# A change to a kernel

A Trainium2 kernel in Tile. Each change is traced through the code before it is run; then its result is given, and at the end why.

## The inputs

From the reference program:

~~~python
D_MODEL = 1024
BATCH = 1
SEQ = 1024
DEPTH = 1
DEC_BATCH = 1
DEC_SEQ = 512
PAST_LEN = 128
HEAD_DIM = 64
GW = D_MODEL // 4
N_HEADS = GW // HEAD_DIM
MLA_Q_RANK = D_MODEL // 4
MLA_KV_RANK = D_MODEL // 8
MLA_NOPE_DIM = HEAD_DIM
MLA_ROPE_DIM = HEAD_DIM // 2
MLA_V_DIM = HEAD_DIM
ROPE_BASE = 10000.0
ATTN_BLOCK = 128
GRID_W = 64
NA_KH_MAX = 8
NA_KW = 16
NA_QROWS = 2
NA_QCOL = 16
NA_KCOL = 32
HG_CHUNK = 32
RW_W_RANK = 64
RW_A_RANK = 64
RW_G_RANK = 128
RW_DECAY_SCALE = math.exp(-0.5)
RW_GN_EPS = 64e-5
N_EXPERTS = 16
D_EXPERT = 512
CAPACITY = 2
D_PLE = 256
ALPHA = (2 * DEPTH) ** 0.25
BETA = (8 * DEPTH) ** -0.25
A_COLS = MLA_Q_RANK + MLA_KV_RANK + MLA_ROPE_DIM
B_COLS = 3 * GW
C_COLS = 5 * GW
D_COLS = 3 * GW + 2 * RW_W_RANK + 2 * RW_A_RANK + RW_G_RANK
D_IN = A_COLS + B_COLS + C_COLS + D_COLS
F32 = jnp.float32
kernel_name = 'hybrid_bidir_mla_natten_hgrn2_rwkv7_ecmoe_encoder'
~~~

The reference program's inputs, by name, type and shape:

~~~text
x_prompt: float32 [1, 1024, 1024]
x_sample: float32 [1, 512, 1024]
p_prompt: float32 [1, 1, 1024, 256]
p_sample: float32 [1, 1, 512, 256]
w_in: float32 [1, 1024, 3616]
mla_gq: float32 [1, 256]
mla_gkv: float32 [1, 128]
mla_wuq: float32 [1, 256, 384]
mla_wuk: float32 [1, 128, 256]
mla_wuv: float32 [1, 128, 256]
na_bias: float32 [1, 4, 15, 31]
hg_lb: float32 [1, 2, 256]
hg_gnorm: float32 [1, 256]
rw_mu: float32 [1, 2, 1152]
rw_w0: float32 [1, 2, 256]
rw_w_up: float32 [1, 2, 64, 256]
rw_a0: float32 [1, 2, 256]
rw_a_up: float32 [1, 2, 64, 256]
rw_g_up: float32 [1, 128, 256]
rw_kk: float32 [1, 256]
rw_ka: float32 [1, 256]
rw_rk: float32 [1, 256]
rw_ln_w: float32 [1, 256]
rw_ln_b: float32 [1, 256]
w_out: float32 [1, 1024, 1024]
ln1_g: float32 [1, 1024]
ln1_b: float32 [1, 1024]
moe_router: float32 [1, 1024, 16]
moe_w1: float32 [1, 16, 1024, 512]
moe_w3: float32 [1, 16, 1024, 512]
moe_w2: float32 [1, 16, 512, 1024]
ln2_g: float32 [1, 1024]
ln2_b: float32 [1, 1024]
ple_gate: float32 [1, 1024, 1024]
ple_proj: float32 [1, 256, 1024]
~~~

## The kernel

This version passes the check below. Parts that the changes do not touch are left out, as marked.

~~~python
import math
import numpy as np
import concourse.bass as bass
import concourse.tile as tile
from concourse import mybir
from concourse.masks import make_identity
F32 = mybir.dt.float32
F32R = mybir.dt.float32r
I32 = mybir.dt.int32
U32 = mybir.dt.uint32
F16 = mybir.dt.float16
U8 = mybir.dt.uint8
# ... lines 13 to 15 left out
PSUM = bass.MemoryType.PSUM
NP_, NS_ = 1024, 512
T = NP_ + NS_
D = 1024
KT = D // 128
ALPHA = 2.0 ** 0.25
KAPPA = math.exp(-0.5)
NEG = -1.0e30
G = 2
GRAIN = 2
MAN = True
OPRIO = 2
D_SPAN = 660.0
C_LOAD = 6.0
# ... lines 30 to 36 stand in the diff
AHEAD = 1
UP = (3, 3, 6, 30)
SUM = 2.0
POST = (10, 4)
PIN = 3
PINN = 14
RT = (1.5, 2.5)
D_LAT = (1.2, 1.2, 1.8)
EXP_LN = 6
HG_LEVELS = (1, 2, 4, 8)
RQ = (("p", 0, NP_), ("s", NP_, NS_))
class Ctx:
    pass
class Sched:
# ... lines 51 to 55 left out
    def add(self, gen, prio, delay=0.0, pace=None, end=None):
        self.streams.append([prio, self.t + delay, gen, pace, end])
    def run(self):
        while self.streams:
# ... lines 60 to 70 left out
            except StopIteration:
                self.streams.remove(best)
# ... lines 73 to 75 left out
def mm(nc, out, lhsT, rhs, start, stop, share=1.0):
    n = 1
    for s in rhs.shape[1:]:
        n *= s
    dt = rhs.dtype
    SCHED[0].charge(max(n * (1.68 if dt == F32 else 0.42 if n >= 192 or dt != F32R else 1.68), 27.0) * share * 1e-3)
    return nc.tensor.matmul(out, lhsT, rhs, start=start, stop=stop, skip_group_check=True)
# ... lines 83 to 92 left out
def split(nc, hi, lo, src, eng_lo):
    nc.scalar.copy(hi, src)
    eng_lo.tensor_tensor(lo, src, hi.bitcast(F32), op=ALU.subtract)
def parts(nc, pool, x, eng, bufs):
    h, l = (pool.tile(list(x.shape), F32R, name="part" + p, bufs=bufs) for p in "hl")
# ... lines 98 to 128 left out
class Join:
    def __init__(self, S, then):
        self.S, self.n, self.then, self.done = S, 1, then, False
    def add(self, gen, delay, prio=0):
        self.n += 1
        self.S.add(gen, prio, delay, end=self.leave)
    def leave(self):
        self.n -= 1
        if not self.n:
            self.done = True
            self.then()
class Proj:
    def __init__(self, c):
        nc, tc, I = c.nc, c.tc, c.I
        self.c = c
        self.pxs = tc.alloc_tile_pool(name="pxs", bufs=1)
        self.pw = tc.alloc_tile_pool(name="pw", bufs=2)
        self.po = tc.alloc_tile_pool(name="po", bufs=2)
        self.pxp = tc.alloc_tile_pool(name="pxp", bufs=1)
        self.pz = tc.alloc_tile_pool(name="pz", bufs=1)
        c.dx = tc.alloc_tile_pool(name="dx", bufs=1, space=PSUM)
        c.nd = 0
        self.pp = [tc.alloc_tile_pool(name=f"pp1{i}", bufs=n, space=PSUM) for i, n in enumerate((3, 2))]
# ... lines 152 to 155 left out
        self.first = [self.load_w(6, nc.vector)]
# ... lines 157 to 162 left out
        st = self.pz.tile([128, T], F32, name="zr")[:, 0:1024].rearrange("p (j n) -> p j n", j=2)
# ... lines 164 to 169 left out
        return self.pz.tile([128, T], F32, name="zD", bufs=6)
    def load_w(self, i, eng=None):
        nc = self.c.nc
        st = self.pw.tile([128, KT, 128], F32, name="wst", bufs=1)
# ... lines 174 to 181 left out
    def bank(self):
        self.nb += 1
        pp = self.pp[1] if len(self.pp) > 1 and self.nb % 5 < 2 else self.pp[0]
        return pp.tile([128, 512], F32, name="ps1")
    def three(self, ps, w, k, b, ncol=128):
# ... lines 187 to 189 left out
        ops = [(wh, xh), (wh, xl)] + ([(wl, xh)] if wl is not None else [])
# ... lines 191 to 217 left out
        ps = self.ppS.tile([128, 512], F32, name="pss")
# ... lines 219 to 223 left out
        ps = self.ppS.tile([128, 512], F32, name="pss")
# ... lines 225 to 227 left out
    def zo(self):
        return self.po.tile([128, 512], F32, name="zo")
    def up(self, src, j):
        c, nc = self.c, self.c.nc
        for sl in BLOCKS:
# ... lines 233 to 249 left out
        for hp in range(2):
# ... lines 251 to 264 left out
        for sl in BLOCKS:
# ... lines 266 to 277 left out
        for sl in BLOCKS:
# ... lines 279 to 283 left out
    def group_D(self):
        c, nc = self.c, self.c.nc
        join = Join(c.S, self.start_D)
        banks = [self.bank() for _ in range(5)] + [c.dx.tile([128, 512], F32, name="d")]
        pair = [banks[0:3], banks[3:6]]
        for w, ps in zip(self.first, pair):
# ... lines 290 to 298 left out
        def tile_(i):
            out = []
            yield from self.project(i, out)
            self.z = self.shifted(i, out)
# ... lines 303 to 306 left out
        for hp in range(2):
# ... lines 308 to 324 left out
    def turn(self, o, j, sl):
        c, nc = self.c, self.c.nc
        pv = self.bank().rearrange("p (a b) -> p a b", b=128)
# ... lines 328 to 333 left out
    def rest(self, blocks, then):
        c, nc = self.c, self.c.nc
        join = Join(c.S, then)
        for i in range(9, 29):
# ... lines 338 to 340 left out
            def done(b, sl, ps):
                o = self.zo()
                if i < 17:
                    j = i - 9
                    if j < 2:
                        nc.scalar.copy(o, ps)
# ... lines 347 to 358 left out
                elif i < 25:
                    nc.scalar.copy(o, ps)
                    join.add(self.turn(o, i - 21, sl), 1.5)
                else:
                    nc.scalar.copy(o[:ncol], ps[:ncol])
                    nc.sync.dma_start(c.zA[i - 25, 0:ncol, sl], o[:ncol])
            yield from self.project(i, [], ncol, done, blocks)
        join.leave()
        while not join.done:
            yield 0.5
    def finish_p(self):
        self.pp.pop().release()
        self.pxp.release()
        self.c.start_C()
    def finish_s(self):
        for p in (self.pp[0], self.c.dx, self.po, self.pw, self.pxs):
            p.release()
        self.c.dx = None
        self.c.after_P1()
def rwkv_streams(c, hp, pool, tmp, bank, st):
    nc = c.nc
    tile_ = lambda nm, shape, dt=F32: pool.tile([128] + shape, dt, name=f"{nm}{hp}")
    dbl = lambda nm, shape: pool.tile([128] + shape, F32, name=f"{nm}{hp}", bufs=2)
    heads = [(h, slice(h * 64, h * 64 + 64), slice(64 - h * 64, 128 - h * 64)) for h in range(2)]
    W = G * 64
    tok = lambda dd, i: (i if dd == 0 else G - 1 - i) * 64
    v3 = lambda ap: ap.rearrange("p d (n t) -> p d n t", t=64)
    idb, id16 = (x[:, None, None, :].to_broadcast([128, 2, G, 64]) for x in (c.id64, c.id16))
    units = [(dd, i, h, hs, vs) for dd in range(2) for i in range(G) for h, hs, vs in heads]
    lat = lambda us: us * c.dlat
    half = lambda: bank()[:, 0:2 * W].rearrange("p (d n t) -> p d n t", d=2, n=G)
    mI = lambda li, b: c.maskI[:, li, b:b + 2, None, :].to_broadcast([128, 2, G, 64])
    groups = [(nm, base, n // W, gi) for nm, base, n in RQ for gi in range(n // W)]
    def prep(nm, base, ng, gi):
        t0s = (base + gi * W, base + (ng - 1 - gi) * W)
        zz = tmp.tile([128, 2, 3, W], F32, name="zz")
        sa = tmp.tile([128, 2, 2, W], F32, name="sa")
        v_ = tile_("v", [2, W])
        for dd in range(2):
            ts_ = slice(t0s[dd], t0s[dd] + W)
            nc.sync.dma_start(sa[:, dd], c.dS[dd][hp][:, :, ts_])
            nc.sync.dma_start(zz[:, dd], c.dR[hp][:, 0:3, ts_])
            nc.sync.dma_start(v_[:, dd], c.dR[hp][:, 3, ts_])
        r_, k_, kk = (zz[:, :, j, :] for j in range(3))
        s, a = sa[:, :, 0, :], sa[:, :, 1, :]
        cu = tmp.tile([128, 2, 2, W], F32, name="cu")
        nc.vector.tensor_tensor_scan(cu[:, 0, 0], c.rst, s[:, 0], 0.0, op0=ALU.mult, op1=ALU.add)
        nc.vector.tensor_tensor_scan(cu[:, 0, 1, ::-1], c.rst, s[:, 1, ::-1], 0.0,
                                     op0=ALU.mult, op1=ALU.add)
        nc.vector.tensor_tensor(cu[:, 1], cu[:, 0], s, op=ALU.subtract)
        ee = tmp.tile([128, 3, 2, W], F32, name="ee")
        nc.scalar.activation(ee[:, 0:2], cu, AF.Exp, scale=-KAPPA)
        nc.scalar.activation(ee[:, 2], cu[:, 0], AF.Exp, scale=KAPPA)
        KR = pool.tile([128, 2, G, 2, 64], F32, name=f"KR{hp}", bufs=2)
        nc.vector.tensor_tensor(KR[:, :, :, 0, :], v3(kk), v3(ee[:, 1]), op=ALU.mult)
        nc.gpsimd.tensor_tensor(KR[:, :, :, 1, :], v3(r_), v3(ee[:, 0]), op=ALU.mult)
        WL = pool.tile([128, 2, G], F32, name=f"WL{hp}", bufs=2)
        nc.vector.tensor_copy(WL[:, 0], v3(ee[:, 0])[:, 0, :, 63])
        for i in range(G):
            nc.vector.tensor_copy(WL[:, 1, i:i + 1], v3(ee[:, 0])[:, 1, G - 1 - i, 0:1])
        KA = tile_("KA", [2, G, 3, 64])
        t1 = tmp.tile([128, 2, 2, W], F32, name="cu")
        nc.gpsimd.tensor_tensor(t1[:, 0], kk, a, op=ALU.mult)
        nc.vector.tensor_scalar(t1[:, 1], a, c.vecD[:, 1, hp:hp + 1], c.vecD[:, 5, hp:hp + 1],
                                op0=ALU.mult, op1=ALU.add)
        nc.vector.tensor_tensor(t1[:, 1], t1[:, 1], k_, op=ALU.mult)
        nc.vector.tensor_tensor(KA[:, :, :, 0, :], v3(t1[:, 0]), v3(ee[:, 2]), op=ALU.mult)
        nc.gpsimd.tensor_tensor(KA[:, :, :, 1, :], v3(t1[:, 1]), v3(ee[:, 2]), op=ALU.mult)
        nc.scalar.copy(KA[:, :, :, 2, :], KA[:, :, :, 0, :])
        return t0s, v_, KR, WL, KA
    def post(b, place=0):
        sl = slice(b * 256, (b + 1) * 256)
        if place == 0:
            zz = tmp.tile([128, 4, 256], F32, name="pz")
            zz, gg = zz[:, 0:2], zz[:, 2:4]
        else:
            zz, gg = (tmp.tile([128, n // W, W], F32, name=nm).rearrange("p a w -> p (a w)")[:, 0:512]
                      .rearrange("p (a t) -> p a t", a=2)
                      for nm, n in ((("zz", 6 * W), ("ee", 6 * W)) if place == 1 else (("sa", 4 * W), ("cu", 4 * W))))
        for dd in range(2):
            nc.sync.dma_start(zz[:, dd], c.dO[dd][hp][:, sl])
        nc.sync.dma_start(gg, c.dG[hp][:, :, sl])
        o, sq = zz[:, 0], zz[:, 1]
        def mean(x):
            ps = bank()[:, 0:256]
            mm(nc, ps, c.bmean, x, True, True)
            return ps
        nc.vector.tensor_tensor(o, o, sq, op=ALU.add)
        yield lat(POST[0])
        ps = mean(o)
        nc.vector.scalar_tensor_tensor(o, ps, -1.0, o, op0=ALU.mult, op1=ALU.add)
        nc.gpsimd.tensor_tensor(sq, o, o, op=ALU.mult)
        yield lat(POST[1])
        ps = mean(sq)
        exp_and_ln(c)
        nc.scalar.activation(sq, ps, AF.Ln, bias=c.eps[:, 0:1])
        nc.scalar.activation(sq, sq, AF.Exp, scale=-0.5)
        nc.vector.tensor_tensor(o, o, sq, op=ALU.mult)
        nc.vector.tensor_scalar(o, o, c.vecD[:, 3, hp:hp + 1], c.vecD[:, 4, hp:hp + 1], op0=ALU.mult, op1=ALU.add)
        for x, op in enumerate((ALU.add, ALU.mult)):
# ... lines 459 to 472 stand in the diff
        for g in range(len(groups)):
            while st.scanned < g - 1:
# ... lines 475 to 487 stand in the diff
            with in_order(c):
                for dd, i, h, hs, vs in units:
                    j = tok(dd, i) // 64
                    mm(nc, two[h][:, dd, i, :], KA[hs, dd, j, h:h + 2, :], KR[hs, dd, j, :, :], True, True, 0.5)
            for h, hs, vs in heads:
                ps = two[h]
                for o, A in ((0, AK), (64, AR)):
                    nc.vector.tensor_tensor(A[:, :, h], ps[:, :, :, o:o + 64],
                                            c.maskA[:, :, h, None, o:o + 64].to_broadcast([128, 2, G, 64]), op=ALU.mult)
                nc.scalar.copy(Mh[hs], AK[hs, :, h])
            yield lat(2.6)
            def values():
                ps = half()
                for dd in range(2):
                    for i in range(G):
                        for h, hs, vs in heads:
                            o = tok(dd, i)
                            mm(nc, ps[vs, dd, i, :], v_[hs, dd, o:o + 64], c.ident[hs, hs], True, True, 0.5)
                nc.scalar.copy(VU[64:128, 0], ps[64:128])
                nc.vector.tensor_copy(VU[0:64, 1], ps[0:64])
            def keys():
                two = [half() for h in range(2)]
                with in_order(c):
                    for dd, i, h, hs, vs in units:
                        tp(nc, two[h][:, dd, i, :], KA[hs, dd, tok(dd, i) // 64, h:h + 2, :], c.ident[hs, hs], 0.3)
                for h in range(2):
                    nc.scalar.copy(KTt[:, :, h], two[h])
            def from_values():
                ps = half()
                for dd, i, h, hs, vs in units:
                    mm(nc, ps[hs, dd, i, :], AK[vs, dd, h, i, :], VU[vs, h, dd, i, :], True, True, 0.5)
                nc.scalar.copy(NV, ps)
            ps = half()
            for dd, i, h, hs, vs in units:
                mm(nc, ps[hs, dd, i, :], Mh[hs, dd, i, :], c.id16[hs], True, True)
            nc.vector.copy_predicated(X, mI(0, 0), ps)
# ... lines 524 to 570 stand in the diff
                yield 0.3
            t0s, KR, WL, AR, KTt, VU, NV, XT = ready.pop(0)
            if gi == 0:
                S = pool.tile([128, 2, 64], F32, name=f"S{hp}", bufs=2)
                nc.vector.memset(S, 0.0)
            og = tile_("og", [2, W])
            for i in range(G):
                ps = bank()[:, 0:128].rearrange("p (d t) -> p d t", d=2)
                for dd in range(2):
                    for h, hs, vs in heads:
                        mm(nc, ps[hs, dd, :], KR[hs, dd, tok(dd, i) // 64, 0, :], S[hs, dd, :], True, True, 0.5)
                R = tile_("R", [2, 64])
                nc.vector.tensor_tensor(R, ps, NV[:, :, i, :], op=ALU.add)
                SW = tile_("Sw", [2, 64])
                nc.gpsimd.tensor_tensor(SW, S, WL[:, :, i:i + 1].to_broadcast([128, 2, 64]), op=ALU.mult)
                yield lat(1.4)
                ps = bank()[:, 0:128].rearrange("p (d t) -> p d t", d=2)
                for dd in range(2):
                    for h, hs, vs in heads:
                        mm(nc, ps[hs, dd, :], XT[hs, dd, i, :], R[hs, dd, :], True, True, 0.5)
                nc.vector.tensor_scalar(VU[0:64, 0, :, i, :], ps[0:64], -1.0, None, op0=ALU.mult)
                nc.scalar.activation(VU[64:128, 1, :, i, :], ps[64:128], AF.Copy, scale=-1.0)
                yield lat(1.5)
                ps = bank()[:, 0:256].rearrange("p (x d t) -> p x d t", x=2, d=2)
                for dd in range(2):
                    for h, hs, vs in heads:
                        mm(nc, ps[hs, 0, dd, :], KTt[:, dd, h, i, :], VU[:, h, dd, i, :], True, True, 0.5)
                with in_order(c):
                    for dd in range(2):
                        for h, hs, vs in heads:
                            mm(nc, ps[hs, 1, dd, :], VU[:, h, dd, i, :], AR[:, dd, h, i, :], dd == 0, False, 0.5)
                    for dd in range(2):
                        for h, hs, vs in heads:
                            mm(nc, ps[hs, 1, dd, :], S[hs, dd, :], KR[hs, dd, tok(dd, i) // 64, 1, :], False, True, 0.5)
                S1 = pool.tile([128, 2, 64], F32, name=f"S{hp}", bufs=2)
                for dd in range(2):
                    nc.vector.scalar_tensor_tensor(S1[:, dd], ps[:, 0, dd], WL[:, dd, i:i + 1], SW[:, dd],
                                                   op0=ALU.mult, op1=ALU.add)
                S = S1
                for dd in range(2):
                    o = tok(dd, i)
                    nc.scalar.copy(og[:, dd, o:o + 64], ps[:, 1, dd])
                yield lat(1.5)
            for dd in range(2):
                nc.sync.dma_start(c.dO[dd][hp][:, t0s[dd]:t0s[dd] + W], og[:, dd])
            st.scanned = g + 1
            st.frac = (g + 1) / len(groups)
            for b in range(base // 256, base // 256 + ng // 2):
                if max(b * 2 + 2 - base // W, ng - b * 2 + base // W) == gi + 1:
                    if g + 1 < len(groups):
                        c.posts.append(post(b))
                    else:
                        c.scans.n += 1
                        c.S.add(post(b, (c.last + 1) % 3), PRI_P, 0.0, end=c.scans.leave)
                        c.last += 1
# ... lines 626 to 632 stand in the diff
    z = pool.tile([128, 3, 512], F32, name="zc")
    for j, row in enumerate((hp, 2 + hp, 4 + hp)):
        nc.sync.dma_start(z[:, j, :], c.zC[row, :, sl])
    q = z[:, 0, :]
    Q = pool.tile([128, 2, 512], F32, name="Qc", bufs=2)
    K = pool.tile([128, 2, 512], F32, name="Kc")
    nc.vector.tensor_scalar(K, z[:, 1:3, :], -1.0, 1.0, op0=ALU.mult, op1=ALU.add)
    nc.vector.tensor_tensor(Q, z[:, 1:3, :], q[:, None, :].to_broadcast([128, 2, 512]), op=ALU.mult)
    heads = [(j, slice(j * 64, j * 64 + 64)) for j in range(2)]
# ... lines 642 to 644 left out
    bank = lambda: pp.tile([128, 4, 128], F32, name="mmC")
    tiles = [(i, slice(i * 128, (i + 1) * 128)) for i in range(4)]
    def both(QC, KC):
        two = [bank() for j in range(2)]
# ... lines 649 to 653 left out
    def combine(w, KC):
        QC = pool.tile([128, 512], F32, name="QC", bufs=2)
        v = lambda ap: ap.rearrange("p (n two w) -> p n two w", two=2, w=w)
        nc.scalar.copy(v(QC)[:, :, 1, :], v(Q[:, 0, :])[:, :, 1, :])
        nc.gpsimd.tensor_copy(v(QC)[:, :, 0, :], v(Q[:, 1, :])[:, :, 0, :])
        nc.scalar.copy(v(KC)[:, :, 0, :], v(K[:, 0, :])[:, :, 0, :])
# ... lines 660 to 666 left out
        for dd in range(2):
# ... lines 668 to 676 left out
    for j, ps in enumerate(both(q, KZ[0])):
        nc.scalar.copy(att[:, :, j, :], ps)
    yield 1.0
    ops = combine(1, KZ[1])
    yield 2
    for w in (1, 2, 4, 8):
        nxt = None
        Fp = double(w, Fp)
        nxt = combine(2 * w, KZ[w.bit_length() % 2 ^ 1])
        for j, ps in enumerate(both(*ops)):
            nc.vector.copy_predicated(att[:, :, j, :], c.maskH[:, HG_LEVELS.index(w), None, :]
                                      .to_broadcast([128, 4, 128]), ps)
        yield 3.5
        ops = nxt
    Fp = double(16, Fp)
    ups = both(*ops)
    yield 0.5
    for i, tl in tiles:
        for g0 in range(0, 128, 64):
            a, b = (slice(i * 128 + g0 + x, i * 128 + g0 + x + 32) for x in (0, 32))
# ... lines 697 to 704 left out
        for j, hs in heads:
            mm(nc, ups[j][0:64, i, 64:128], K[hs, 0, a], Q[hs, 0, b], True, True, 0.3)
            mm(nc, ups[j][64:128, i, 0:64], K[hs, 1, b], Q[hs, 1, a], True, True, 0.3)
    for j, hs in heads:
# ... lines 709 to 712 left out
    KTt = pool.tile([128, 4, 2, 128], F32, name="KTc", bufs=2)
    for dd in range(2):
        ps = bank()
# ... lines 716 to 720 left out
def hgrn_stream(c, pool, pp):
    nc = c.nc
    KZ = [pool.tile([128, 512], F32, name=f"KZ{b}") for b in range(2)]
    for nm, base, n in RQ:
# ... lines 725 to 727 left out
        for hp in range(2):
            V = pool.tile([128, 8, 128], F32, name="Vc")
# ... lines 730 to 734 left out
            S = [pool.tile([128, 8, 64], F32, name=f"Sc{dd}") for dd in range(2)]
            for a in range(nt - 1):
                ps = pp.tile([128, 4, 128], F32, name="mmC")[:, 0:2, 0:64]
                for dd in range(2):
                    i = a if dd == 0 else nt - 1 - a
                    Q, KTt, att, Fp = parts[i // 4]
# ... lines 741 to 752 left out
            for b in range(n // 512):
                Q, KTt, att, Fp = parts[b]
# ... lines 755 to 761 left out
                both = [(a, b * 4 + a, j) for a in range(4) for j in range(2)]
# ... lines 763 to 785 left out
def attend(c, pool, units, bank):
    nc = c.nc
    def scores(u, j, n, nb, w):
# ... lines 789 to 791 left out
        for o in range(nb):
            sl = slice(o * w, (o + 1) * w)
            ps = bank("sc")[:, 0:w]
            ops = u.qk(j, sl)
# ... lines 796 to 806 left out
        st = u.st
# ... lines 808 to 822 left out
    def values(v):
        po = bank("pt")
# ... lines 825 to 840 left out
    units, one, two, due = iter(units), None, None, 0.0
    while True:
        u = next(units, None)
        if not (u or one or two):
            return
        if u:
            if u.delay:
                yield u.delay
            n = u.nk * 128
# ... lines 850 to 852 left out
            u.st = pool.tile([128, 10, 2], F32, name="st", bufs=4)
# ... lines 854 to 857 left out
        if one:
            yield max(due - c.S.t, 0.0)
            turn(one, 0)
            yield 0
        if u:
            scores(u, 1, n, nb, w)
            weights(u, n, nb, w)
            due = c.S.t + (n * 3.4e-3 + 0.9 if u.bias is None else n * 2.2e-3 + 0.6)
# ... lines 866 to 870 left out
def outputs(c, pool, row, base, bufs):
    ot = [None]
    def put(x, t, view, po):
        if x == 0:
            ot[0] = pool.tile([128, 512], F32, name="ob", bufs=bufs)
        dst, src = view(ot[0], po)
        c.nc.vector.tensor_copy(dst, src)
        if x == 3:
            o = base + t // 4 * 512
            c.nc.sync.dma_start(c.oTd[row, :, o:o + 512], ot[0])
    return put
def natten_stream(c, pool, base, n, bank):
    nc = c.nc
    R = n // 64
    nr = min(R, 12)
    nk = nr // 4
    grid = lambda ap: ap.rearrange("p (r c) -> p r c", c=64)
    tiles = lambda ap: ap.rearrange("p (r b c) -> p b r c", b=4, c=16)
    first = [min(max(cb * 16 - 8, 0), 32) for cb in range(4)]
    table = c.I["na_p" if R == 16 else "na_s"]
    def load(hp):
        ops = []
        for j in range(2):
            hs = slice(j * 64, j * 64 + 64)
            q, kh, kl = (pool.tile([128, n], F32R, name="q" + x, bufs=2) for x in ("q", "kh", "kl"))
            for row, hi in ((hp, q), (2 + hp, kh)):
                for o in range(0, n, 512):
                    sl = slice(o, o + 512)
                    st = pool.tile([128, 512], F32, name="qst")
                    for x in range(2):
                        nc.sync.dma_start(st[x * 64:x * 64 + 64], c.zB[row, hs, base + o:base + o + 512])
                    src = tiles(st) if row == hp else st
                    nc.scalar.copy(hi[:, sl], src)
# ... lines 904 to 918 stand in the diff
            if k is not None:
# ... lines 920 to 948 stand in the diff
    wkv = aw.tile([128, 2, 256], F32, name="wkv")
    g = aw.tile([128, 3], F32, name="gA")
    one = aw.tile([128, 1], F32, name="oneA")
    cs = aw.tile([128, 8, 2, 16], F32, name="cs")
    nc.vector.memset(one, 1.0)
    nc.sync.dma_start(wuq, I["wuq"])
    nc.sync.dma_start(wkv, I["wukv"])
    nc.sync.dma_start(g, I["gA"])
    nc.sync.dma_start(cs, I["cossin"])
# ... lines 958 to 960 left out
    bank = lambda: c.bank("pt")
    qk = [[aw.tile([128, 2, n], F32R, name=f"qk{x}{p}") for p in "hl"] for x in range(2)]
    for x in qk[0] + qk[1]:
        nc.gpsimd.memset(x[96:128].bitcast(F32), 0.0)
    def rope(x, t0, nh, rp):
# ... lines 966 to 969 left out
        for i, (x_, f) in enumerate(((x1, co), (x2, si), (x1, si), (x2, co))):
            nc.gpsimd.tensor_tensor(rp[:, i], x_, f, op=ALU.mult)
        nc.gpsimd.tensor_tensor(x1, rp[:, 0], rp[:, 1], op=ALU.subtract)
# ... lines 973 to 976 left out
    def prepare_(hp, V, x):
        work = lambda nm, bufs=1: aw.tile([128, 1024], F32, name=f"{nm}{x}", bufs=bufs)
        for tb in range(x, nt // 2, 2):
            ts_ = slice(base + tb * 256, base + tb * 256 + 256)
# ... lines 981 to 984 left out
            if hp == 0:
# ... lines 986 to 991 left out
                ps = bank()
# ... lines 993 to 996 left out
                for a in range(2):
                    mm(nc, ps[:, 64 + a * 32:96 + a * 32], kr[:, a * 128:(a + 1) * 128], c.both, True, True)
# ... lines 999 to 1008 left out
            both = work("qA")
            qs, ks = (both[:, i * 384:i * 384 + 384].rearrange("p (a h d) -> p a h d", a=2, h=2) for i in range(2))
# ... lines 1011 to 1035 left out
    for hp in range(2):
        V = aw.tile([128, nt, 128], F32, name="VA")
        yield from side_by_side(c, [prepare_(hp, V, x) for x in range(2)])
        units = []
        put = outputs(c, aw, hp, base, 1)
        for t in range(nt):
# ... lines 1042 to 1046 left out
            view = lambda ot, po, t=t: (ot[:, t % 4 * 128:t % 4 * 128 + 128], po)
# ... lines 1048 to 1051 left out
    live = [[c.S.t, g] for g in gens]
    while live:
        live.sort(key=lambda s: s[0])
# ... lines 1055 to 1060 left out
class Ring:
    SIZES = (8, 6)
    def __init__(self, c, pool):
        I = c.I
        self.c, self.pools, self.got, self.used = c, [(pool, pool, 2)], [], 0
        self.src = []
        for e in range(16):
            for f in range(4):
                self.src += [I["moe_w1"][e, f], I["moe_w3"][e, f]]
            self.src += [I["moe_w2"][e, f * 128:(f + 1) * 128, :] for f in range(4)]
        self.src += [I["ple_gate"][:, k, :] for k in range(KT)]
        self.wo = [self.load(i, I["w_out"][:, i, :], c.nc.gpsimd) for i in range(8)]
    def load(self, i, src, eng, late=False):
        nc = self.c.nc
        x = int(i % sum(self.SIZES) >= self.SIZES[0])
        pool = self.pools[x][0]
        h, l = (pool.tile([128, D], F32R, name="mw" + p, bufs=self.SIZES[x]) for p in "hl")
        _, sp, n = self.pools[-1]
        st = sp.tile([128, D], F32, name="mst", bufs=n)
        if late:
            self.c.tc.keep_in_program_order(nc.scalar.dma_start(st, src))
        else:
            nc.sync.dma_start(st, src)
        split(nc, h, l, st, eng)
        return h, l
    def ahead(self, n, eng=None, late=False):
        while len(self.got) < n:
            self.got.append(self.load(len(self.got), self.src[len(self.got)], eng or self.c.nc.vector, late))
    def piece(self):
        self.used += 1
        self.ahead(self.used)
        return self.got[self.used - 1]
# ... lines 1093 to 1118 left out
class Out:
    def __init__(self, c):
        nc, tc, I = c.nc, c.tc, c.I
        self.c = c
        self.o2 = tc.alloc_tile_pool(name="o2", bufs=2, side="right", reuse_waits="tile")
        self.pj = tc.alloc_tile_pool(name="pj", bufs=1, side="right", reuse_waits="tile")
        self.pp = tc.alloc_tile_pool(name="ppO", bufs=2, space=PSUM, side="right", reuse_waits="tile")
# ... lines 1126 to 1136 left out
        ps = self.bank("pq", False)
# ... lines 1138 to 1146 left out
        self.end = Join(c.S, self.finish)
    def prep(self, t):
        c, nc, o2 = self.c, self.c.nc, self.o2
        tl = slice(t * 128, (t + 1) * 128)
        oh = o2.tile([128, KT, 128], F32R, name="oh")
        ol = o2.tile([128, KT, 128], F32R, name="ol")
        os_ = o2.tile([128, KT, 128], F32, name="os")
        nc.sync.dma_start(os_, c.oTd[:, :, tl].rearrange("k p t -> p k t"))
        split(nc, oh, ol, os_, nc.gpsimd)
        xr = o2.tile([128, D], F32, name="xr")
        nc.sync.dma_start(xr, c.I["x"][tl, :])
        return oh, ol, xr
    def main(self):
# ... lines 1160 to 1167 left out
        for nm, base, n in RQ:
# ... lines 1169 to 1171 left out
            if nm == "s":
                self.pq = c.tc.alloc_tile_pool(name="ppQ", bufs=2, space=PSUM, reuse_waits="tile")
            nxt = self.prep(base // 128)
            for t in range(base // 128, (base + n) // 128):
                oh, ol, xr = nxt
                if t + 1 < (base + n) // 128:
                    nxt = self.prep(t + 1)
# ... lines 1179 to 1181 left out
                    ps = self.pp.tile([128, 512], F32, name="po")
# ... lines 1183 to 1214 left out
    def load_proj(self):
        c, nc = self.c, self.c.nc
        self.pl = c.tc.alloc_tile_pool(name="pl", bufs=2, reuse_waits="tile")
        self.pw = []
        for k in range(2):
            st = self.pl.tile([128, D], F32, name="pjst")
            nc.sync.dma_start(st, c.I["ple_proj"][:, k, :])
            self.pw.append([self.pl.tile([128, D], F32R, name=f"pj{x}{k}", bufs=1) for x in "hl"])
# ... lines 1223 to 1226 left out
        st = mx.tile([128, 2, 128], F32, name="pst", bufs=4)
        nc.sync.dma_start(st, c.I["pT"][:, :, tl])
        ph = mx.tile([128, 2, 128], F32R, name="p_h", bufs=4)
        pl = mx.tile([128, 2, 128], F32R, name="p_l", bufs=4)
# ... lines 1231 to 1234 left out
            ps = self.pp.tile([128, 512], F32, name="po")
# ... lines 1236 to 1242 left out
    def bank(self, name, late):
        return (self.pq if late else self.pp).tile([128, 512], F32, name=name, bufs=2 if late else 1)
# ... lines 1245 to 1258 left out
        st = o2.tile([128, 4], F32, name="affs")
# ... lines 1260 to 1262 left out
        nc.scalar.activation(e, e, AF.Exp, bias=st[:, 1:2], accum_out=st[:, 2:3])
# ... lines 1264 to 1271 left out
    def top_k(self, nm, base, n):
        c, nc = self.c, self.c.nc
        cap = n // 8
# ... lines 1275 to 1310 left out
    def finish(self):
        for p in (self.pq, self.pl, self.pp, self.pj, self.o2):
            p.release()
        self.c.after_out()
class Tail:
    def __init__(self, c):
        nc, tc, I = c.nc, c.tc, c.I
        self.c = c
        self.mw = tc.alloc_tile_pool(name="mw", bufs=1, reuse_waits="tile")
        self.mx = tc.alloc_tile_pool(name="mx", bufs=2, reuse_waits="tile")
        self.pp = tc.alloc_tile_pool(name="ppM", bufs=2, space=PSUM, reuse_waits="tile")
# ... lines 1322 to 1325 left out
        for nm, ix in (("p", c.idx["p"][:, e:e + 1]), ("s", c.pairs[:, e // 2:e // 2 + 1])):
# ... lines 1327 to 1336 left out
    def turn(self, got, xT, k2):
        c, nc = self.c, self.c.nc
        e, xg = got
        ks = slice(k2 * 2, k2 * 2 + 2)
# ... lines 1341 to 1347 left out
        for t, o, w, own in ((xT, 0, n, slice(0, n)), (self.xs, 192, 64, slice(0, 64))):
# ... lines 1349 to 1356 left out
    def main(self):
        c, nc, mx, pp = self.c, self.c.nc, self.mx, self.pp
# ... lines 1359 to 1365 left out
        for e in range(16):
# ... lines 1367 to 1392 left out
            for nm, cap in (("p", 128), ("s", 64)):
                y = mx.tile([cap, D], F32, name="y" + nm, bufs=1)
                g = c.gate[nm]
                ps = [pp.tile([128, 512], F32, name="py", bufs=3) for b in range(2)]
                for f, b in [(f, b) for f3 in ((0, 1, 2), (3,)) for b in range(2) for f in f3]:
                    wh, wl = w2[f]
                    bs = slice(b * 512, (b + 1) * 512)
                    hi, both, lo = h_[:, f, 0:128], h_[:, f, 128:256], h_[:, f, 256:384]
                    ops = [(hi, wh), (hi, wl), (lo, wh)] if nm == "p" else [(both, wh), (both, wl)]
# ... lines 1402 to 1435 left out
    def ple(self):
# ... lines 1437 to 1443 left out
        nxt = [self.ple_load(0), self.ple_load(1)]
# ... lines 1445 to 1452 left out
                ps = self.pp.tile([128, 512], F32, name="py", bufs=3)
# ... lines 1454 to 1479 left out
    def release(self):
        for p in (self.f2, self.pp, self.mw):
            p.release()
def load_consts(c, pool):
    nc, I = c.nc, c.I
    def ld(name, shape, dt=F32):
# ... lines 1486 to 1517 left out
        for nm, n, dst in (("maskI", 1152, c.maskI), ("maskH", 640, c.maskH), ("bones", 128, c.bones)):
# ... lines 1519 to 1523 left out
        nc.scalar.activation(c.bmean, st, AF.Copy, scale=1.0 / 64)
# ... lines 1525 to 1530 left out
def consts_np():
# ... lines 1532 to 1538 left out
    for dd in range(2):
# ... lines 1540 to 1548 left out
    mI = np.zeros((128, 6, 3, 64), np.float32)
    r = p[:, None] % 64
    for li in range(6):
        w = 1 << li
        same = r // (2 * w) == t // (2 * w)
# ... lines 1554 to 1558 left out
    for li in range(4):
# ... lines 1560 to 1571 left out
def na_layout(bias, R):
    nr = min(R, 12)
    table = np.concatenate([bias.reshape(4, 15 * 31), np.full((4, 1), NEG, np.float32)], 1)
    out = []
    for rb in range(R // 8):
        for cb in (0, 1, 3):
# ... lines 1578 to 1580 left out
            rs, cs = np.clip(qr - 4, 0, R - 8), np.clip(qc - 8, 0, 48)
            ok = (kr >= rs) & (kr < rs + 8) & (kc >= cs) & (kc < cs + 16)
            entry = np.where(ok, np.clip(kr - qr + 7, 0, 14) * 31 + np.clip(kc - qc + 15, 0, 30), 15 * 31)
            out.append(table[:, entry].reshape(2, 2, 128, nr * 32).transpose(0, 2, 1, 3))
    return np.ascontiguousarray(np.stack(out, 1))
def prepare(inp):
# ... lines 1587 to 1602 left out
    o["na_p"], o["na_s"] = (na_layout(inp["na_bias"][0], n // 64) for n in (NP_, NS_))
# ... lines 1604 to 1606 left out
    o["w_out"] = cc(inp["w_out"][0].reshape(KT, 128, D).transpose(1, 0, 2))
# ... lines 1608 to 1611 left out
    for n in ("moe_w1", "moe_w3"):
        o[n] = cc(inp[n][0].reshape(16, KT, 128, 4, 128).transpose(0, 3, 2, 1, 4).reshape(16, 4, 128, D))
    o["moe_w2"] = inp["moe_w2"][0]
    o["ple_gate"] = cc(inp["ple_gate"][0].reshape(KT, 128, D).transpose(1, 0, 2))
    o["ple_proj"] = cc(inp["ple_proj"][0].reshape(2, 128, D).transpose(1, 0, 2))
# ... lines 1617 to 1624 left out
def build(nc, tc, I, outs):
    c = Ctx()
    c.nc, c.tc, c.I, c.out = nc, tc, I, outs
    c.gate, c.idx = {}, {}
    c.S = SCHED[0] = Sched()
    pool = lambda name, bufs=1, **kw: tc.alloc_tile_pool(name=name, bufs=bufs, reuse_waits="tile", **kw)
    c.sel = tc.alloc_tile_pool(name="sel", bufs=1)
    c.ident = c.sel.tile([128, 128], F32, name="ident")
    make_identity(nc, c.ident)
    c.both = c.sel.tile([64, 32], F32, name="both")
    nc.vector.tensor_tensor(c.both, c.ident[0:64, 0:32], c.ident[0:64, 32:64], op=ALU.add)
    cst = tc.alloc_tile_pool(name="cst", bufs=1, side="right")
    alloc_dram(c)
    open_ = {}
    def start_D():
        dp = pool("dp", side="right")
        tmp = pool("dtmp", side="right")
        pp = pool("ppD", 2, side="right", space=PSUM)
        open_["D"] = [pp, tmp, dp]
# ... lines 1644 to 1650 stand in the diff
            st = Ctx()
            st.frac = 0.0
            for i, gen in enumerate(rwkv_streams(c, hp, dp, tmp, bank, st)):
                c.scans.n += 1
                c.S.add(gen, PRI_D[i], hp * 3.0, pace=lambda st=st, hp=hp: t0 + (st.frac + hp / 24) * D_SPAN,
# ... lines 1656 to 1661 stand in the diff
            cw.release()
            c.before_A.leave()
            c.scans.leave()
        c.S.add(hgrn_stream(c, cw, ppC), PRI_C, 3, end=end_C)
    def after_P1():
        c.projected = True
        c.dlat = D_LAT[2]
        if MAN:
            c.manual.__exit__(None, None, None)
        c.top = pool("top")
        c.ppA = pool("ppA", 2, space=PSUM)
        first_B()
    def banks(pools):
        turn = {x: [p for p in pools for i in range(p[1])] for x in ("sc", "pt")}
        def bank(tag):
            x = turn[tag].pop(0)
            turn[tag].append(x)
            return x[0].tile([128, 512], F32, name=tag, bufs=x[1])
        return bank
    def first_B():
        pB = pool("aB")
        def end():
            pB.release()
# ... lines 1685 to 1730 stand in the diff
    c.start_D, c.start_C, c.after_P1, c.after_out = start_D, start_C, after_P1, after_out
    c.projected, c.freed, c.mixed, c.sets = False, False, {"p": 0, "s": 0}, 0
    if MAN:
        c.manual = tc.manual_schedule(engines={mybir.EngineType.PE})
        c.manual.__enter__()
    proj = Proj(c)
    load_consts(c, cst)
    c.S.add(proj.group_D(), 2)
    c.S.run()
    open_["ow"].release()
    c.top.release()
    c.sel.release()
_OUTS = (("p", (NP_, D)), ("s", (NS_, D)))
def kernel(**inputs):
    import concourse.bacc as _bacc
    import concourse.tile as _tile
    from concourse.bass_utils import run_bass_kernel_spmd as _run
# ... lines 1748 to 1751 left out
    for name, a in arrays.items():
        key = f"in_{name}_dram"
        feed[key] = a
        ins[name] = nc.dram_tensor(key, a.shape, mybir.dt.from_np(a.dtype), kind="ExternalInput").ap()
    outs = {nm: nc.dram_tensor(f"out_{i}_dram", shape, F32, kind="ExternalOutput").ap()
            for i, (nm, shape) in enumerate(_OUTS)}
# ... lines 1758 to 1763 left out
~~~

## The check

Each version is built for the chip and then run in the instruction-level simulator with its race detector on. The run must end, and the outputs must be finite and agree with the reference within bounds. A version can fail by a data race, a semaphore race, a deadlock, NaN or inf, wrong values, a read of memory that it has not written, or a refusal by the build. The simulator fills memory that was never written with NaN and refuses most reads of bytes that still belong to an earlier tile. Tile gives a tile its slot at its first write; tiles of one tag take their slots in the order in which the code first writes them, while other ready work may be reordered; a deadlock over slots is found when the kernel is built. The race detector takes semaphore waits and drains, with what follows from them, as order. Queue order serves between TensorE's matmuls and transposes, except in the row-tile case below; on another engine it does not order a compute instruction's write after an earlier compute instruction's read, whatever the distance. It also counts as data races, when nothing orders them, two engines on one PSUM bank and 32-partition quadrant, reads included; two matmuls from different row tiles of one tiling mode into one bank and quadrant; and two Pool instructions in which different Q7 cores both read or both write the same 16 partitions, the cores being counted from each operand's start partition. A wait on an engine's compute instruction covers its earlier compute instructions. Most reads of SBUF or PSUM bytes last written under another tensor's name are refused, padding included.

## Change 1, to the kernel above

~~~diff
--- before.py
+++ after.py
@@ -30,7 +30,7 @@
 PRI_C = -2
 PRI_A = 0
 PRI_B = 2
-PRI_D = (-1, -4)
+PRI_D = (-1, -4, -2)
 PRI_P = 1
 ROUTE = 1.0
 TOPK = 2.5
@@ -459,14 +459,51 @@
             nc.gpsimd.tensor_tensor(o, o, gg[:, x], op=op)
         nc.sync.dma_start(c.oTd[6 + hp, :, sl], o)
         yield 0
-    ready = []
-    st.scanned = 0
+    ready, halves = [], []
+    st.scanned = st.inverted = 0
     def one_post():
         if c.posts and c.S.t >= c.due:
             try:
                 c.due = c.S.t + next(c.posts[0])
             except StopIteration:
                 c.posts.pop(0)
+    def level(li, Mh, X, X0, H):
+        ps = half()
+        for dd, i, h, hs, vs in units:
+            mm(nc, ps[hs, dd, i, :], Mh[hs, dd, i, :], X[hs, dd, i, :], True, True)
+        nc.scalar.copy(H, ps)
+        yield lat(1.7)
+        ps = bank().rearrange("p (x d n t) -> p x d n t", x=2, d=2, n=G)
+        for dd, i, h, hs, vs in units:
+            mm(nc, ps[hs, 1, dd, i, :], X0[hs, dd, i, :], H[hs, dd, i, :], True, True)
+        for dd, i, h, hs, vs in units:
+            mm(nc, ps[hs, 0, dd, i, :], H[hs, dd, i, :], X0[hs, dd, i, :], True, True)
+        nc.vector.copy_predicated(X, mI(li, 0), ps[:, 1])
+        nc.vector.copy_predicated(X0, mI(li, 1), ps[:, 0])
+        if li > 1:
+            one_post()
+        yield lat(2)
+    def second_half(AK, Mh, X, X0, H, done):
+        for li in (4, 5):
+            yield from level(li, Mh, X, X0, H)
+        X32, E = (tile_(nm_, [2, G, 64]) for nm_ in ("X32", "E"))
+        XT = dbl("XT", [2, G, 64])
+        nc.scalar.copy(X32, X)
+        nc.vector.tensor_tensor(E, idb, X, op=ALU.subtract)
+        nc.gpsimd.tensor_copy(XT, X0)
+        yield lat(1.2)
+        ps = half()
+        for dd, i, h, hs, vs in units:
+            mm(nc, ps[hs, dd, i, :], AK[hs, dd, h, i, :], X32[hs, dd, i, :], True, True, 0.5)
+        nc.vector.tensor_tensor(E, ps, E, op=ALU.add)
+        yield lat(1.7)
+        ps = half()
+        for dd, i, h, hs, vs in units:
+            mm(nc, ps[hs, dd, i, :], E[hs, dd, i, :], XT[hs, dd, i, :], True, True, 0.5)
+        nc.vector.tensor_tensor(XT, ps, XT, op=ALU.add)
+        yield lat(1.7)
+        ready.append((*done, XT))
+        st.inverted += 1
     def invert():
         nxt = prep(*groups[0])
         yield lat(20)
@@ -475,13 +512,15 @@
                 yield 0.5
             got, nxt = nxt, None
             t0s, v_, KR, WL, KA = got
-            AK = tile_("AK", [2, 2, G, 64])
+            wide = c.dp2
+            own = lambda nm, shape, dt=F32, p=wide if wide and g % 2 else pool: p.tile([128] + shape, dt, name=f"{nm}{hp}")
+            AK = own("AK", [2, 2, G, 64])
             AR = dbl("AR", [2, 2, G, 64])
-            Mh = tile_("Mh", [2, G, 64], F16)
+            Mh = own("Mh", [2, G, 64], F16)
             KTt = dbl("KT", [2, 2, G, 64])
             VU = dbl("VU", [2, 2, G, 64])
             NV = dbl("NV", [2, G, 64])
-            X, X0, H = (tile_(nm_, [2, G, 64], F16) for nm_ in ("X", "X0", "H"))
+            X, X0, H = (own(nm_, [2, G, 64], F16) for nm_ in ("X", "X0", "H"))
             nc.gpsimd.tensor_copy(X, id16)
             nc.gpsimd.tensor_copy(X0, id16)
             two = [bank().rearrange("p (d n t) -> p d n t", d=2, n=G) for h in range(2)]
@@ -524,47 +563,29 @@
             nc.vector.copy_predicated(X0, mI(0, 1), Mh)
             values()
             yield lat(2)
-            for li in range(1, 6):
-                ps = half()
-                for dd, i, h, hs, vs in units:
-                    mm(nc, ps[hs, dd, i, :], Mh[hs, dd, i, :], X[hs, dd, i, :], True, True)
-                nc.scalar.copy(H, ps)
-                if li == 1:
+            for li in (1, 2, 3):
+                if li == 2:
                     keys()
                 if li == 3:
                     from_values()
-                yield lat(1.7)
-                ps = bank().rearrange("p (x d n t) -> p x d n t", x=2, d=2, n=G)
-                for dd, i, h, hs, vs in units:
-                    mm(nc, ps[hs, 1, dd, i, :], X0[hs, dd, i, :], H[hs, dd, i, :], True, True)
-                for dd, i, h, hs, vs in units:
-                    mm(nc, ps[hs, 0, dd, i, :], H[hs, dd, i, :], X0[hs, dd, i, :], True, True)
-                nc.vector.copy_predicated(X, mI(li, 0), ps[:, 1])
-                nc.vector.copy_predicated(X0, mI(li, 1), ps[:, 0])
-                if li > 1:
-                    one_post()
-                yield lat(2)
-            if g + 1 < len(groups):
+                yield from level(li, Mh, X, X0, H)
+                if not nxt and g + 1 < len(groups) and li > 1 and st.scanned >= g:
+                    nxt = prep(*groups[g + 1])
+            half_ = second_half(AK, Mh, X, X0, H, (t0s, KR, WL, AR, KTt, VU, NV))
+            if wide:
+                halves.append(half_)
+            else:
+                yield from half_
+            if not nxt and g + 1 < len(groups):
                 while st.scanned < g:
                     yield 0.5
                 nxt = prep(*groups[g + 1])
-            X32, E = (tile_(nm_, [2, G, 64]) for nm_ in ("X32", "E"))
-            XT = dbl("XT", [2, G, 64])
-            nc.scalar.copy(X32, X)
-            nc.vector.tensor_tensor(E, idb, X, op=ALU.subtract)
-            nc.gpsimd.tensor_copy(XT, X0)
-            yield lat(1.2)
-            ps = half()
-            for dd, i, h, hs, vs in units:
-                mm(nc, ps[hs, dd, i, :], AK[hs, dd, h, i, :], X32[hs, dd, i, :], True, True, 0.5)
-            nc.vector.tensor_tensor(E, ps, E, op=ALU.add)
-            yield lat(1.7)
-            ps = half()
-            for dd, i, h, hs, vs in units:
-                mm(nc, ps[hs, dd, i, :], E[hs, dd, i, :], XT[hs, dd, i, :], True, True, 0.5)
-            nc.vector.tensor_tensor(XT, ps, XT, op=ALU.add)
-            yield lat(1.7)
-            ready.append((t0s, KR, WL, AR, KTt, VU, NV, XT))
+    def finish():
+        while st.inverted < len(groups):
+            if halves:
+                yield from halves.pop(0)
+            else:
+                yield 0.5
     def scan():
         for g, (nm, base, ng, gi) in enumerate(groups):
             while not ready:
@@ -626,7 +647,7 @@
         while c.posts:
             one_post()
             yield max(c.due - c.S.t, 0.3)
-    return invert(), scan()
+    return invert(), scan(), finish()
 def hgrn_prep(c, pool, pp, KZ, hp, t0, parts):
     nc = c.nc
     sl = slice(t0, t0 + 512)
@@ -904,15 +925,15 @@
                     lo, r = (q, slice(64, 128)) if row == hp else (kl, slice(0, 128))
                     nc.gpsimd.tensor_tensor(lo[r, sl], src[r], hi[r, sl].bitcast(F32), op=ALU.subtract)
             ops.append([q, grid(kh), grid(kl)])
-        V = pool.tile([128, 4, R // 4, 128], F32, name="VB", bufs=2)
+        V = pool.tile([128, 4, R // 4, 128], F32, name="VB")
         src = c.zVI[base:base + n, hp * 128:hp * 128 + 128].rearrange("(b r w) d -> r w b d", r=4, w=64)
         for cb, c0 in enumerate(first):
             for r in range(4):
                 nc.sync.dma_start(V[r * 32:r * 32 + 32, cb], src[r, c0:c0 + 32])
         return ops, V
-    def units():
+    def units(hp):
         rbs = range(R // 8)
-        kinds = [(hp, rb, x) for hp in range(2) for rb in rbs for x in range(3)]
+        kinds = [(hp, rb, x) for rb in rbs for x in range(3)]
         bias, nxt = {}, iter(kinds)
         def fetch():
             k = next(nxt, None)
@@ -920,29 +941,29 @@
                 bias[k] = pool.tile([128, 2, nk * 128], F32, name="btile", bufs=3)
                 nc.sync.dma_start(bias[k], table[k[0], k[1] * 3 + k[2]])
         fetch()
-        for hp in range(2):
-            ops, V = load(hp)
-            put = outputs(c, pool, 2 + hp, base, 2)
-            for rb in rbs:
-                k0 = max(rb * 8 - 4, 0)
-                for cb, c0 in enumerate(first):
-                    if cb != 2:
-                        fetch()
-                    u = Ctx()
-                    u.nk, u.cap, u.delay, u.turned = nk, nk * 128, 0, 4
-                    t = rb * 4 + cb
-                    qs, ks = slice(t * 128, t * 128 + 128), (slice(k0, k0 + nr), slice(c0, c0 + 32))
-                    u.qk = lambda j, sl, ops=ops, qs=qs, ks=ks: [(ops[j][0][:, qs], ops[j][x][:, ks[0], ks[1]])
-                                                                 for x in (1, 2)]
-                    if t == 0:
-                        u.delay = 8 + hp * 4
-                    u.bias = lambda j, b=bias[hp, rb, min(cb, 1) + (cb == 3)]: b[:, j]
-                    u.V = lambda a, j, V=V, cb=cb, k0=k0: V[:, cb, k0 // 4 + a, j * 64:j * 64 + 64]
-                    view = lambda ot, po, cb=cb: (grid(ot)[:, :, cb * 16:cb * 16 + 16],
-                                                  po.rearrange("p (r c) -> p r c", c=16))
-                    u.put = lambda po, put=put, cb=cb, t=t, view=view: put(cb, t, view, po)
-                    yield u
-    yield from attend(c, pool, units(), bank)
+        ops, V = load(hp)
+        put = outputs(c, pool, 2 + hp, base, 2)
+        for rb in rbs:
+            k0 = max(rb * 8 - 4, 0)
+            for cb, c0 in enumerate(first):
+                if cb != 2:
+                    fetch()
+                u = Ctx()
+                u.nk, u.cap, u.delay, u.turned = nk, nk * 128, 0, 4
+                t = rb * 4 + cb
+                qs, ks = slice(t * 128, t * 128 + 128), (slice(k0, k0 + nr), slice(c0, c0 + 32))
+                u.qk = lambda j, sl, ops=ops, qs=qs, ks=ks: [(ops[j][0][:, qs], ops[j][x][:, ks[0], ks[1]])
+                                                             for x in (1, 2)]
+                if t == 0:
+                    u.delay = 8
+                u.bias = lambda j, b=bias[hp, rb, min(cb, 1) + (cb == 3)]: b[:, j]
+                u.V = lambda a, j, V=V, cb=cb, k0=k0: V[:, cb, k0 // 4 + a, j * 64:j * 64 + 64]
+                view = lambda ot, po, cb=cb: (grid(ot)[:, :, cb * 16:cb * 16 + 16],
+                                              po.rearrange("p (r c) -> p r c", c=16))
+                u.put = lambda po, put=put, cb=cb, t=t, view=view: put(cb, t, view, po)
+                yield u
+    for hp in range(2):
+        yield from attend(c, pool, units(hp), bank)
 def mla_stream(c, aw, base, n):
     nc, I = c.nc, c.I
     wuq = aw.tile([128, 2, 2, 192], F32, name="wuq")
@@ -1644,7 +1665,7 @@
         def bank():
             c.nd += 1
             return (c.dx if c.dx and c.nd % 3 == 0 else pp).tile([128, 512], F32, name="d")
-        c.dlat, c.posts, c.due, c.last = D_LAT[0], [], 0.0, 0
+        c.dlat, c.posts, c.due, c.last, c.dp2 = D_LAT[0], [], 0.0, 0, None
         t0 = c.S.t
         c.scans = Join(c.S, after_scans)
         for hp in range(2):
@@ -1656,6 +1677,8 @@
                         end=c.scans.leave)
     def start_C():
         c.dlat = D_LAT[1]
+        c.dp2 = pool("dp2", side="right")
+        open_["D"].insert(1, c.dp2)
         cw, ppC = pool("cw", side="right"), pool("ppC", 2, side="right", space=PSUM)
         def end_C():
             ppC.release()
@@ -1685,46 +1708,39 @@
             mix("p")
             c.before_A.leave()
         c.S.add(natten_stream(c, pB, 0, NP_, banks([(c.ppA, 2)])), PRI_B, 0, end=end)
-    def first_A():
-        pA = pool("aA")
-        c.ppX = pool("ppX", 1, side="right", space=PSUM)
-        c.bank = banks([(c.ppA, 2), (c.ppX, 1)])
+    def latent():
+        c.bank = banks([(c.ppA, 2)])
+        for nm, base, n in RQ:
+            p = pool("aA")
+            yield from mla_stream(c, p, base, n)
+            p.release()
+            mix(nm)
+        c.ppA.release()
+        c.freed = True
+    def last_B():
+        pB = pool("aB", side="right")
+        pp = open_["D"][0]
         def end():
-            pA.release()
-            mix("p")
-            sample()
-        c.S.add(mla_stream(c, pA, 0, NP_), PRI_A, 0, end=end)
-    def sample():
-        pA, pB = pool("aA"), pool("aB")
-        c.bank = banks([(c.ppA, 2)])
-        def end():
-            for p in (pB, pA, c.ppA, c.ppX):
-                p.release()
-            c.mixed["s"] = 2
-            c.freed = True
-            ready.leave()
-        both = Join(c.S, end)
-        both.add(mla_stream(c, pA, NP_, NS_), 0, PRI_A)
-        both.add(natten_stream(c, pB, NP_, NS_, banks([(c.ppX, 1)])), 0, PRI_B)
-        both.leave()
+            pB.release()
+            pp.release()
+            mix("s")
+            open_["ow"] = pool("ow", side="right")
+            c.ring = Ring(c, open_["ow"])
+            c.S.add(out(), OPRIO)
+        c.S.add(natten_stream(c, pB, NP_, NS_, lambda tag: pp.tile([128, 512], F32, name="d")), PRI_B, 0, end=end)
     def mix(nm):
         c.mixed[nm] += 1
     def after_scans():
         for p in open_["D"][1:]:
             p.release()
         cst.release()
-        open_["ow"] = pool("ow", side="right")
-        c.ring = Ring(c, open_["ow"])
-        ready.leave()
-    def start_out():
-        open_["D"][0].release()
-        c.S.add(out(), OPRIO)
+        last_B()
     def out():
         while not c.freed:
             yield 0.1
         yield from Out(c).main()
-    ready, c.before_A = Join(c.S, start_out), Join(c.S, first_A)
-    ready.n = c.before_A.n = 2
+    c.before_A = Join(c.S, lambda: c.S.add(latent(), PRI_A))
+    c.before_A.n = 2
     def after_out():
         tail = Tail(c)
         c.S.add(tail.main(), 0, end=tail.release)
~~~

### Trace

1. Hunks in order.
- `PRI_D` gains a third entry.
- `rwkv_streams`: new `halves`, `st.inverted`, `level()` and `second_half()`. These touch `X`, `X0`, `H`, `Mh`, `AK`, `X32`, `E`, `XT` and the PSUM tag `d`.
- `invert`: `AK`, `Mh`, `X`, `X0`, `H` come from `own`, in `c.dp2` for odd `g` once that pool exists. `keys()` moves to before level 2 and `from_values()` to before level 3. `prep(g+1)` may run inside the level loop. Levels 4 and 5 and the refinement may go to `finish()`.
- `natten`: `VB` goes from 2 slots to 1, and `attend` runs once per `hp`.
- `build`: `dp2` is allocated in `start_C`. `first_A`, `sample`, `start_out` and pool `ppX` go. `latent()` runs MLA p, then s. `last_B()` runs natten s after the scans on the bank tag `d`, then allocates `ow` and starts `out()`.

2. Do the streams register and end? The pairs loop `for i, gen in enumerate(rwkv_streams(...))` now sees three generators, and `PRI_D[i]` has index 2. Each does `c.scans.n += 1` and leaves at its end. `RQ` gives 1024/128 + 512/128 = 12 groups. `finish` ends at `st.inverted` = 12. Each call of `second_half` increments once, inline or deferred, and each group makes exactly one. `st.inverted` is set before the generators start, and `c.dp2 = None` is set before the streams are created. The count closes.

3. Do single-slot tiles in `own` get a new first write while an older tile still has unissued readers? Take `AK` with `dp2` present. g=1 is in `dp2`, g=2 in `dp`, g=3 in `dp2`. Group 3 starts only after `nxt = prep(groups[3])`, made in iteration g=2 under `st.scanned >= g` or after `while st.scanned < g`, so scanned is at least 2. That means scan of group 1 is traced. Scan of 1 pops an entry that only `ready.append((*done, XT))` at the end of `second_half` makes. So every read of group 1's `AK`, `Mh`, `X`, `X0`, `H` precedes group 3's first writes. The last group, g=11, has g=9 as its slot's former owner: prep(11) needs scanned >= 10, so group 9 is scanned. Closed.

4. The transition: if group 2 runs with `wide` None, its half runs inline by `yield from half_`. Group 3 then sees `dp2` and defers. Group 4 goes back to `dp`, whose last owner, group 2, ended inline. If the last narrow group is odd, say 3, it used `dp` and ended inline before group 4 writes `dp`. `wide` is read once per iteration, so no group is split between the choices. Closed.

5. `X32` and `E` have one slot. Deferred halves run one at a time in `finish`, from `halves.pop(0)`, and an inline half ends before any deferred half exists. So their writes follow the earlier reads. `XT` has two slots: group g's takes that of g-2. Group g exists only when scanned >= g-1, so group g-2 is scanned. Closed.

6. The early `prep`. `KA` has one slot, and prep(g+1) writes it during iteration g. Its readers in group g are the first product, just after `AK`'s allocation, and `keys()`. `keys()` runs before level 2, while the early prep needs `li > 1` and follows `yield from level(...)`, so after level 2 at the earliest. `v_` has one slot too, and its reader `values()` runs before the loop. `KR` and `WL` have two: group g+1 takes the slot of g-1, and `st.scanned >= g` says g-1 is scanned. Had the bound been `li > 0`, the new `KA` would be written in trace order before `keys()` reads the old one; it is not.

7. `AR`, `KT`, `VU`, `NV` have two slots. In iteration g+1 they take those of g-1, scanned by then. In scan, `VU[0:64, 0, ...]` is written with the solution, while `from_values()` reads only `VU[vs, h]`, the halves that `values()` wrote. It is traced at `li == 3`, before `second_half` is created and so before `ready`. `NV` and `KTt` are likewise written before the append. Values agree with before: levels 1 to 3, then 4 and 5, with the same masks `mI(li, 0)` and `mI(li, 1)`.

8. Does any PSUM tile stay open over a yield, now that three streams per head pair share tag `d`? In `level`, `half()` is evacuated by `nc.scalar.copy(H, ps)` before the yield, and the full bank by two `copy_predicated`. In `second_half`, each `ps` is consumed by a `tensor_tensor` before its yield. In scan each bank is also emptied before its yield. `two` and `keys` open two banks and empty both in one uninterrupted stretch. With PE in manual order, each later bank waits only for readers already traced. No cycle.

9. Operands: `nc.gpsimd.tensor_copy(X, id16)` and the copy to `XT` are SBUF to SBUF. PSUM readers are ScalarE and VectorE, with one PSUM input each. The Trainium skill's PSUM page allows a VectorE instruction at most one PSUM tensor input; `tensor_tensor(E, ps, E)` keeps that. In `level`, head h uses row tile h and output partitions `hs`, so the two row tiles write different quadrants. Legal.

10. Shared `tmp` tags: `zz`, `sa`, `cu`, `ee` carry no `hp`, but `prep` has no yield. The final posts use places 1, 2, 0, 1, and those of place 1 hold `zz`/`ee` over yields. Could the other head pair's last prep come in between? Its prep(11) comes when its group 9 is scanned, earlier than or as early as before. The pace term `hp / 24` puts hp1 about half a group behind. Even with overlap the waiting write is a sync DMA, while the post's remaining work is on other engines. The body of `Sched` is left out, so exact times cannot be formed. No cycle is visible.

11. natten. With `VB` at one slot, `load(1)` runs when `attend` for hp 0 has returned, that is when `not (u or one or two)`, so all value products of hp 0 are traced. `q`, `kh`, `kl` take two tiles per `hp` in two slots, and the same drain covers them. Bias: `kinds` holds 3 per `rb`, with one fetch up front plus one at `cb` 0, 1, 3. At cb=0 kinds 0 and 1 are present, at cb=1 and 2 index 1 is used, at cb=3 index 2. For the last `rb` the extra fetch gets None. Each key is present before its use.

12. Banks of `last_B`: `pp.tile(..., name="d")`, 2 slots for `sc` and `pt` together, where before `ppX` gave 1 each. For n=512, nk = 2, so 256 score columns fit one bank. One slot per tag sufficed, so at most one `sc` and one `pt` need be live, which is two. The evacuating lines in `scores` are left out. The RWKV users of `d` are gone, since `last_B` follows `after_scans`. MLA p now has 2 `sc` banks where it had 3. Its scores need 1024/512 = 2 per head; holding both heads' would have needed 4, more than the old 3, so at most one head's pair is open. Two suffice.

13. Pool stacks. Right SBUF: cst, dp, tmp, dp2, cw. `end_C` releases cw, and it also holds `c.scans`, so `after_scans` comes later and releases `open_["D"][1:]` = dp2, tmp, dp, then cst. `insert(1, ...)` gives that order. Then `aB` goes right and is released before `ow`. `ppC` is above `ppD` and is gone by then. Left: each `aA` is released before the next, then `ppA`. PSUM peak is ppA 4 + ppD 2 + ppC 2 = 8 banks. `out()` waits for `c.freed`, and `ppD` is released before `out()` is added.

14. Completion counts: p gets one `mix` from `first_B` and one from `latent`; s gets one from `latent` and one from `last_B`. Both reach the 2 that `c.mixed["s"] = 2` used to set. `c.before_A.n = 2` is met by `end_C` and `first_B`. `c.ring` is built before `out()`, and no printed earlier use exists.

15. Space: `dp2` holds per hp 2048 + 4 × 512 = 4096 bytes, 8 KiB in all. In the natten p phase `VB` loses 4·4·128·4 = 8192 bytes, an exact offset. In the projection phase with `cw` open there is no offset, and the total cannot be formed because tiles of `Proj` and C are left out. Natten s on the right replaces D and cst, and `ow` now comes no earlier than before.

16. Weighing: no ordering fault found. The riskiest new access is group g+2's write into `AK`/`X` slots beside a deferred half of g, closed by `ready.append` preceding `st.scanned = g + 1` and prep's bound. What remains is the 8 KiB in the projection phase and scheduler timing. The forecast is that the version passes.

Verdict before the run: it passes the check (chance of passing: 77 in 100).

### Result

The version deadlocked.

~~~text
DeadlockException: Deadlock detected!
Tile ee_14982 (needed by I-14985, InstDMACopy from kernel.py::440) is waiting for a slot of tag 'ee' (without tag= or offset=, a tile's tag is its name) of pool 'dtmp' (bufs=1); all of that tag's slots are held by ee_14928.
Tile zz_14981 (needed by I-14984, InstDMACopy from kernel.py::439) is waiting for a slot of tag 'zz' (without tag= or offset=, a tile's tag is its name) of pool 'dtmp' (bufs=1); all of that tag's slots are held by zz_14927.
Tile pz_14976 (needed by I-14977, InstDMACopy from kernel.py::439) is waiting for a slot of tag 'pz' (without tag= or offset=, a tile's tag is its name) of pool 'dtmp' (bufs=1); all of that tag's slots are held by pz_14969.
Tile p_h_19348 (needed by I-19350, InstTensorCopy from kernel.py::94) is waiting for a slot of tag 'p_h' (without tag= or offset=, a tile's tag is its name) of pool 'pl' (bufs=4); all of that tag's slots are held by p_h_19193, p_h_19247, p_h_19280, p_h_19315.
Tile pst_19472 (needed by I-19473, InstDMACopy from kernel.py::1249) is waiting for a slot of tag 'pst' (without tag= or offset=, a tile's tag is its name) of pool 'pl' (bufs=4); all of that tag's slots are held by pst_19346, pst_19379, pst_19412, pst_19445.
If the tiles on a line above must be live at the same time, raise bufs= for their tag or give some of them another tag.
  line 1774, in kernel: with _tile.TileContext(nc, schedule_with_timeline_sim=True) as tc:
~~~

## Trying a fix

Step 10 saw posts holding shared tags over yields, but not this cycle. Lines 439 and 440 are the loads in `post`, so `zz_14927` with `ee_14928` and `zz_14981` with `ee_14982` are two place-1 posts, the first and fourth final ones. Likely `pz_14969` is a queued post and `pz_14976` the third final one. The later post is traced before the earlier one has traced its second `mean`. Its own first `mean` can then take a tile of tag `d` ahead of that one: it waits for the held slot, whose holder waits behind it. The split inversion changed the pacing, likely bringing the two ends together. The `pl` lines are likely downstream. A repair must trace each place's posts one after another, without more space, and keep places 1 and 2 clear of a later `prep`, which shares their tags.

~~~diff
--- before.py
+++ after.py
@@ -390,5 +390,7 @@
     mI = lambda li, b: c.maskI[:, li, b:b + 2, None, :].to_broadcast([128, 2, G, 64])
     groups = [(nm, base, n // W, gi) for nm, base, n in RQ for gi in range(n // W)]
+    c.left += len(groups)
     def prep(nm, base, ng, gi):
+        c.left -= 1
         t0s = (base + gi * W, base + (ng - 1 - gi) * W)
         zz = tmp.tile([128, 2, 3, W], F32, name="zz")
@@ -428,4 +430,7 @@
         return t0s, v_, KR, WL, KA
     def post(b, place=0):
+        while place in c.held or (place and c.left):
+            yield 0.3
+        c.held.add(place)
         sl = slice(b * 256, (b + 1) * 256)
         if place == 0:
@@ -459,4 +464,5 @@
             nc.gpsimd.tensor_tensor(o, o, gg[:, x], op=op)
         nc.sync.dma_start(c.oTd[6 + hp, :, sl], o)
+        c.held.remove(place)
         yield 0
     ready, halves = [], []
@@ -1667,4 +1673,5 @@
             return (c.dx if c.dx and c.nd % 3 == 0 else pp).tile([128, 512], F32, name="d")
         c.dlat, c.posts, c.due, c.last, c.dp2 = D_LAT[0], [], 0.0, 0, None
+        c.held, c.left = set(), 0
         t0 = c.S.t
         c.scans = Join(c.S, after_scans)
~~~

A second post of a place now starts only after every access of the first is traced, so none of its bank tiles can precede the holder's. The count of 24 preps reaches zero without any final post, and the scan tails drain `c.posts`, so the waits end. No space is added. What remains is a fault hidden behind this one, in the natten phase on tag `d` or in `Out`, whose lines are partly left out. Chance of passing: 76 in 100.

The patched version passed the check.

The patched version passed, so its waits together cure the fault for the check; it was not run on a chip. They really change the order in which posts of one place are traced. Given up is the interleaved tracing of two posts in the same place, and of place 1 or 2 with any remaining `prep`. The "must" before the patch is too strict: a second slot, had there been room, or tracing the earlier post's second `mean` before the later post's first would also break the cycle described there. The `c.left` hunk was not tested alone, and no message showed that hazard. No further place to mend shows in the printed lines.

## Why change 1 failed

The rule that decides is Tile's: tiles of one tag are first written in the order in which the code writes them. A one-slot tile held over a `yield` is therefore safe beside a second instance of its generator only if the holder needs nothing that a shared tag or a fixed order puts behind work that depends on the waiter. The messages print the slots of `dtmp` but not the link through tag `d`, which is read from the code of `post`. Before the change the places were handed out in the same way with no guard between them, so only timing can have protected these lines; with the body of `Sched` left out, that timing cannot be shown.

On a chip. The build stops while the instructions are being ordered, so no program exists and nothing reaches a chip.

The trace in hindsight. Step 10 is where it failed. It listed "places 1, 2, 0, 1" but tested only a post against `prep`, never the repeated 1 or place 0 against `c.posts`. It closed on "the post's remaining work is on other engines". That is false: the closing `nc.sync.dma_start(c.oTd[6 + hp, :, sl], o)` is on sync, and the engine is not what matters, since the older post still needs a tag `d` bank for `mean(sq)`.

Step 8 is also wrong: "each later bank waits only for readers already traced" ignores that a bank's first writer can itself wait for a `zz` slot. Its premise "With PE in manual order" does not cover the whole run either, since `after_P1` calls `c.manual.__exit__`.

The hazard was visible in print: `post` yields twice while holding its tiles, `tmp` has one buffer, and the change adds `finish` with its own priority and reorders `invert`, which can move when the final posts start. The moment itself could not be computed. Step 10's "earlier than or as early as before" was not derived from anything. Step 15's 4096 bytes per head pair hold on recounting.

To carry over. When a change retimes generators that hold single-slot tiles over a `yield`, list every user of each tag, including two instances of the same generator. Where no guard in the code keeps a pair apart, look for a shared ordered tag or queue that closes a cycle; if one does, add a guard or a slot, or change the order.
